# A change to a kernel

A Trainium2 kernel in raw Bass. Each change is traced through the code before it is run; then its result is given, and at the end why.

## The inputs

From the reference program:

~~~python
D_MODEL = 1024
BATCH = 1
SEQ = 256
DEPTH = 1
HEAD_DIM = 64
FOX_HEADS = 8
NSA_HEADS = 8
NSA_GROUPS = 2
NSA_HPG = NSA_HEADS // NSA_GROUPS
BRANCH_WIDTH = 512
N_BRANCH = 2
N_NSA_BRANCH = 3
ROPE_DIM = HEAD_DIM // 4
ROPE_THETA = 500000.0
Q_BLOCK = 128
CMP_LEN = 32
CMP_STRIDE = 16
CMP_HIDDEN = 2 * HEAD_DIM
SLC_LEN = 64
SLC_TOP = 16
WINDOW = 512
FORGET_BIAS_INIT = 4.0
FORCED_SCORE = 1e9
NEG_INF = -1e30
PEER_HEADS = 8
N_KEYS = 128
N_EXPERTS = N_KEYS * N_KEYS
PEER_QDIM = 256
PEER_TOPK = 16
PEER_CHUNK = 128
RMS_EPS = 1e-6
KV_WIDTH = NSA_GROUPS * HEAD_DIM
IN_SPLITS = (BRANCH_WIDTH, BRANCH_WIDTH, BRANCH_WIDTH, FOX_HEADS, BRANCH_WIDTH,
             KV_WIDTH, KV_WIDTH, KV_WIDTH, KV_WIDTH, KV_WIDTH, KV_WIDTH,
             NSA_HEADS * N_NSA_BRANCH, N_BRANCH * D_MODEL)
D_IN = sum(IN_SPLITS)
DELTA_HEAD_DIM = 128
DELTA_WIDTH = D_MODEL // 2
N_DELTA_HEADS = DELTA_WIDTH // DELTA_HEAD_DIM
SHORT_CONV = 5
CHUNK = 64
POOL_WINDOWS = (2, 4, 8, 16)
def setup_inputs(seed=0):
    out = dict(first_inputs(seed))
    for name, value in second_inputs(seed + 1).items():
        if name != "x":
            out[name + "_2"] = value
    return out
def setup_inputs(seed=0):
    import zlib
    import numpy as np
    out = dict(_drawn_inputs(seed))
    spreads = {}
    factors = {'norm_mix': 4.918,
     'fox_f_bias': 16.986,
     'nsa_cmp_pos': 7.747,
     'norm_ffn': 17.191,
     'norm_mix_w_2': 3.113,
     'head_norm_w_2': 5.809,
     'pool_scale_2': 4.03,
     'norm_ffn_w_2': 4.252,
     'norm_final_w_2': 8.081}
    for name, (base, spread) in spreads.items():
        noise = np.random.default_rng([zlib.crc32(name.encode()), seed]).standard_normal(out[name].shape)
        drawn = base * np.exp(spread * noise) if base else spread * noise
        out[name] = __import__('jax').numpy.asarray(drawn.astype(out[name].dtype))
    for name, factor in factors.items():
        out[name] = (out[name] * factor).astype(out[name].dtype)
    return out
~~~

## The kernel

This version passes the check below. Parts that the changes do not touch are left out, as marked.

~~~python
import concourse.bass as bass
from concourse import mybir
from contextlib import ExitStack
F32 = mybir.dt.float32
F32R = mybir.dt.float32r
U32 = mybir.dt.uint32
ALU = mybir.AluOpType
ACT = mybir.ActivationFunctionType
AX = mybir.AxisListType
P = 128
D = 1024
KB = D // P
S = 256
NT = S // P
HW = 1024
PW = 2048
# ... lines 17 to 21 left out
NKEYS = 128
NEXP, CAP = 16, 32
# ... lines 24 to 30 stand in the diff
    def __call__(self, ins):
        self.n += 1
        ins.then_inc(self.sem, 1)
        self.eng.wait_ge(self.sem, self.n)
class Carve:
    def __init__(self, tile):
        self.tile, self.at = tile, 0
    def __call__(self, *shape):
# ... lines 39 to 43 left out
        names = "abcd"[:len(shape)]
        if len(shape) > 1:
# ... lines 46 to 56 stand in the diff
        sync.dma_start(self.piece(g), src).then_inc(self.loaded[g % self.slots], 16)
    def arrived(self, eng, g, turn=0):
        eng.wait_ge(self.loaded[g % self.slots], 16 * (g // self.slots + 1) + 16 * turn)
def build_kernel(nc, A, out):
    ctx = ExitStack()
    with ctx:
        def sb(stack, name, shape, dt=F32):
            return stack.enter_context(nc.sbuf_tensor(name, shape, dt))
# ... lines 65 to 67 left out
        def sem(name):
            stage_sems.append(nc.alloc_semaphore(name))
            return stage_sems[-1]
# ... lines 71 to 76 left out
        h = sb(ctx, "h", [P, NT, D])
        gains = sb(ctx, "gains", [P, 4, KB])
        ss = sb(ctx, "ss", [P, 4])
# ... lines 80 to 86 stand in the diff
        chain_act, chain_dve = lasting_sem("chain_act"), lasting_sem("chain_dve")
        links = {}
# ... lines 89 to 94 left out
        T.nc, T.A, T.ctx, T.sb, T.sem, T.link, T.ps = nc, A, ctx, sb, sem, link, ps
# ... lines 96 to 101 stand in the diff
        T.stream1 = stream1
        def stream2(g):
            return A["stream2"][g]
        T.stream2 = stream2
        x_loaded = sem("x_loaded")
        with nc.Block() as block:
            @block.sync
            def _(sync):
# ... lines 110 to 116 stand in the diff
                act.dma_start(ident[:, :], A["ident"]).then_inc(consts_loaded, 16)
                act.wait_ge(consts_loaded, 32)
                act.wait_ge(x_loaded, 16)
        T.hT_stack = ExitStack()
        T.hT = sb(T.hT_stack, "hT", [P, KB, S])
        T.split_stack = ExitStack()
        split_tiles(T, T.split_stack, "first")
        mixer1(T)
        merge_and_peer(T)
        first.close()
        next_block()
        T.hT = sb(ctx, "hT2", [P, KB, S])
        second_block(T)
def split_tiles(T, stack, name):
# ... lines 131 to 137 stand in the diff
    bank_ready, bank_free = sem(f"{name}_bank_ready"), sem(f"{name}_bank_free")
# ... lines 139 to 145 stand in the diff
        xs = T.sb(stack, f"{name}_xs", [P, NT, D])
    def pieces_of(eng, body):
        done = 0
        for mode, pieces, dst, func in groups:
            loops = (pieces - 1) // 4 if per == 2 and pieces >= 8 else 0
# ... lines 151 to 157 left out
    def raw(u):
# ... lines 159 to 162 left out
    with nc.Block() as block:
        @block.sync
        def _(sync):
            refill(sync)
        @block.scalar
        def _(act):
            for t in range(NT):
                nc.scalar.activation(xs[:, t, :], h[:, t, :], ACT.Square, accum_out=ss[:, t:t + 1]).then_inc(squares_done, 1)
# ... lines 171 to 177 stand in the diff
            if n_split:
                split_high(0, 0)
                split_high(1, 0)
            for b in range(TB):
                act.wait_ge(bank_ready, b + 1)
                for kk in range(2):
                    k = 2 * b + kk
                    nc.scalar.activation(hT[:, k, :], ps[:, b, kk * S:(kk + 1) * S], ACT.Copy,
                                         scale=T.gains[:, gain, k:k + 1]).then_inc(bank_free, 1)
                if n_split:
                    act.wait_ge(bank_free, 2 * (b + 1))
                    nc.scalar.activation(T.parts[:, 0, 2 * b:2 * b + 2, :], hT[:, 2 * b:2 * b + 2, :], ACT.Copy).then_inc(h_high, 1)
            def body(group, p, n, i):
# ... lines 191 to 196 left out
                else:
# ... lines 198 to 203 stand in the diff
            dve.wait_ge(squares_done, NT)
            nc.vector.tensor_scalar(ss[:, 2:4], ss[:, 0:2], 1.0 / D, EPS, ALU.mult, ALU.add).then_inc(mean_done, 1)
            dve.wait_ge(root_done, 1)
            link(nc.vector.reciprocal(ss[:, 2:4], ss[:, 2:4]))
            for t in range(NT):
                nc.vector.tensor_scalar(xs[:, t, :], h[:, t, :], ss[:, 2 + t:3 + t], None, ALU.mult).then_inc(scaled, 1)
            def split_low(u, i):
                dve.wait_ge(w_high, i * 8 + (u + 1))
                high, low = parts_of(u)
                nc.vector.tensor_tensor(low, raw(u), high.bitcast(F32), ALU.subtract).then_inc(w_low, 1)
            if n_split:
                split_low(0, 0)
                split_low(1, 0)
                for b in range(TB):
                    dve.wait_ge(h_high, b + 1)
                    two = slice(2 * b, 2 * b + 2)
                    nc.vector.tensor_tensor(T.parts[:, 1, two, :], hT[:, two, :], T.parts[:, 0, two, :].bitcast(F32),
                                            ALU.subtract).then_inc(h_low, 1)
# ... lines 222 to 227 left out
        def _(pe):
# ... lines 229 to 239 left out
            def body(group, p, n, i):
                mode, bank = group[0], n % 4
                pe.wait_ge(bank_free, i * 4 + (KB + n - 3))
                for half in range(2):
                    g = g0 + (2 * n + half if per == 2 else n)
                    if mode == "F":
# ... lines 246 to 248 left out
                        for k in range(KB):
                            for m, (w, x) in enumerate(((wh, 0), (wl, 0), (wh, 1))):
                                last = nc.tensor.matmul(ps[:, bank, half * S:(half + 1) * S], w[:, k, :], T.parts[:, x, k, :],
                                                        start=(k == 0 and m == 0), stop=(k == KB - 1 and m == 2))
                                if k == 0 and m == 0 and (per == 2 or half == 1):
                                    last.then_inc(ring.used, 1)
# ... lines 255 to 261 stand in the diff
                            for k in range(KB):
                                last = nc.tensor.matmul(ps[:, bank, at:at + P], hT[:, k, t * P:(t + 1) * P], w[:, k, :],
                                                        start=(k == 0), stop=(k == KB - 1))
                        last.then_inc(ring.used, 1)
                    else:
                        if half == 0:
                            ring.arrived(pe, g)
                        w = ring.piece(g).rearrange("p (k c) -> p k c", k=KB)
# ... lines 270 to 272 left out
                        if half == 1:
                            last.then_inc(ring.used, 1)
            pieces_of(pe, body)
            small(pe, small_done)
# ... lines 277 to 283 stand in the diff
EARLY_GATES = 6
G_ATT = G_GATE[EARLY_GATES]
def mixer1(T):
    nc, A, ps, sem = T.nc, T.A, T.ps, T.sem
    stack = ExitStack()
    sb = lambda name, shape: T.sb(stack, name, shape)
    h, hT, ident, ring = T.h, T.hT, T.ident, T.ring1
# ... lines 291 to 307 left out
    def refill(sync):
# ... lines 309 to 313 left out
    def small(pe, done):
# ... lines 315 to 317 left out
        for t in range(NT):
            for k in range(KB):
# ... lines 320 to 329 stand in the diff
    ones_row = carve(S)
# ... lines 331 to 336 left out
    vcmp = sb("vcmp", [16, 2, DH])
# ... lines 338 to 355 stand in the diff
        pe.wait_ge(gate_low, u + 1)
        wh, wl = gate_parts(u)
        for k in range(KB):
            for m, (w, x) in enumerate(((wh, 0), (wl, 0), (wh, 1))):
                last = nc.tensor.matmul(ps[:, 7, (u % 2) * S:(u % 2 + 1) * S], w[:, k, :], T.parts[:, x, k, :],
                                        start=(k == 0 and m == 0), stop=(k == KB - 1 and m == 2))
                if k == 0 and m == 0:
                    last.then_inc(ring.used, 1)
        last.then_inc(gate_done, 1)
    def gate_keep(act, pair):
        act.wait_ge(gate_done, 2 * pair + 2)
        at = MERGE + 2 * pair
        nc.scalar.activation(proj[:, at:at + 2, :].rearrange("p b s -> p (b s)"), ps[:, 7, :], ACT.Copy).then_inc(gate_kept, 1)
    with nc.Block() as block:
        @block.sync
        def _(sync):
            for g in range(G_MIXED + RING1, G_ATT + RING1):
# ... lines 373 to 379 stand in the diff
            def rotate(j):
                b = NQ + 2 * j
                if j >= 2:
                    pe.wait_ge(rot_used, j - 1)
                nc.tensor.matmul(ps[:, j % 2, :], rot[:, :], proj[:, b:b + 2, :].rearrange("p b s -> p (b s)"),
                                 start=True, stop=True).then_inc(rot_done, 1)
            def compress(i):
                j, lh = i // 4, i % 4
                ring.arrived(pe, G_CMP[i])
                w1 = ring.piece(G_CMP[i]).rearrange("p (l c) -> p l c", l=8)
# ... lines 390 to 394 left out
                                                stop=(lh == 3 and ll >= 6), tile_position=(lo, at))
# ... lines 396 to 416 stand in the diff
                pe.wait_ge(hsum_ready, j + 1)
                for grp in range(2):
                    for par in range(2):
                        at = 64 * grp + 32 * par
# ... lines 421 to 427 stand in the diff
                                 start=True, stop=True)
            for grp in range(2):
# ... lines 430 to 450 stand in the diff
            gate_split_high(act, 3)
# ... lines 452 to 466 stand in the diff
            nc.vector.memset(kb[:, :, :, NCMP:], 0.0).then_inc(kb_ready, 1)
# ... lines 468 to 507 left out
FOX, CMP, SLC, WIN = range(4)
def attention(T, stack, proj, vtok, gates, clog, kcmp, vcmp, causal, mask_cmp, sel8,
              gate_split_high, gate_split_low, gate_unit, gate_keep):
    nc, A, ps, sem = T.nc, T.A, T.ps, T.sem
    ring = T.ring1
# ... lines 513 to 530 left out
    late = {3 * p + i: EARLY_GATES + 2 * p + i for p in range(5) for i in range(2)}
    with nc.Block() as block:
        @block.sync
        def _(sync):
            for g in range(G_ATT + RING1, G_BRANCH + RING1):
# ... lines 536 to 542 stand in the diff
            def gate(n):
                if n in late:
                    gate_unit(pe, late[n])
# ... lines 546 to 579 left out
            def values(n):
# ... lines 581 to 583 left out
                first = kind in (FOX, CMP)
                done = sum(1 for u in units[:n] if u[2] in (FOX, WIN))
# ... lines 586 to 635 left out
        def _(act):
# ... lines 637 to 644 left out
            def evacuate(n):
# ... lines 646 to 651 left out
                nc.scalar.activation(pT[0:rows, n % 2, :, 0:blocks, :], src, ACT.Copy).then_inc(pt_sb, 1)
            def output(n):
                t, hg, kind = units[n]
                if kind in (FOX, WIN):
                    act.wait_ge(values_done, n + 1)
                    nc.scalar.activation(yT[:, kind == WIN, 2 * hg:2 * hg + 2, t * P:(t + 1) * P],
                                         ps[:, 6, 0:2 * P].rearrange("p (a s) -> p a s", a=2), ACT.Copy).then_inc(out_sb, 1)
            def gate(n):
# ... lines 660 to 662 left out
                u = EARLY_GATES + 2 * p + 2
                if n % 3 == 1 and u < 16:
                    gate_split_high(act, u)
                if n % 3 == 2:
# ... lines 667 to 672 stand in the diff
def merge_and_peer(T):
    nc, A, ps, sem, ring = T.nc, T.A, T.ps, T.sem, T.ring1
    h, hT, ident = T.h, T.hT, T.ident
    arena, yT, proj = T.arena, T.yT, T.proj
    stack = ExitStack()
    UNITS = NT * HEADS
    PICKS = UNITS * TOPK
# ... lines 680 to 694 left out
    assert carve.at <= 6 * 2 * D
    xs = sc[:, 1, :, :].rearrange("p (t k) c -> p t (k c)", t=NT)
    block16 = lambda i: arena[:, 2 * D * i:2 * D * (i + 1)]
# ... lines 698 to 704 stand in the diff
    spare = T.sb(stack, "peer_slot", [P, 2 * D])
    slot_of = [block16(i) for i in range(6, 12)] + [spare[:, :]]
    AT_ONCE = len(slot_of)
    slot_of += [block16(12), block16(14), block16(15)]
    AFTER_OUT = len(slot_of)
# ... lines 710 to 716 stand in the diff
    uses, turn, before = {}, [], []
    for n in range(PICKS):
        past = uses.setdefault(place_of(n), [])
# ... lines 720 to 731 stand in the diff
        "peer_dot", "peer_gelu", "peer_coef", "peer_diag", "peer_slot_free", "peer_res"))
# ... lines 733 to 735 left out
    landed = [sem(f"peer_landed{i}") for i in range(len(slot_of))]
    xrow = lambda t: ps[:, 2 * t:2 * t + 2, :].rearrange("p b d -> p (b d)")
    tok = lambda t: slice(t * P, (t + 1) * P)
    SPREAD = range(HEADS - 3)
# ... lines 740 to 760 stand in the diff
                pool.wait_ge(idx_ready, u + 1)
                for k in range(TOPK):
                    n = u * TOPK + k
                    if before[n] is not None:
# ... lines 765 to 767 left out
                    elif place_of(n) >= AFTER_OUT:
# ... lines 769 to 775 stand in the diff
        @block.tensor
        def _(pe):
            for c in range(4):
                if c >= 2:
                    pe.wait_ge(up_used, 2 * (c - 1))
                for half in range(2):
                    g = G_BRANCH + 2 * c + half
                    ring.arrived(pe, g)
                    w = ring.piece(g).rearrange("p (k c) -> p k c", k=KB)
                    for n in range(2):
                        for k in range(4):
                            last = nc.tensor.matmul(ps[:, 2 * (c % 2) + n, half * S:(half + 1) * S], w[:, 4 * n + k, :],
# ... lines 788 to 807 stand in the diff
            def transposes(t):
                for b in range(2):
                    pe.wait_ge(scaled, 2 * t + b + 1)
                    for k in range(4):
                        last = nc.tensor.transpose(ps[:, 2 * t + b, k * P:(k + 1) * P], xs[:, t, (4 * b + k) * P:(4 * b + k + 1) * P],
# ... lines 813 to 828 left out
            def queries(u):
# ... lines 830 to 834 left out
                for k in range(KB):
                    for m, (w, x) in enumerate(((wh, 0), (wl, 0), (wh, 1))):
# ... lines 837 to 843 stand in the diff
                pe.wait_ge(sc_sb, hd)
# ... lines 845 to 850 left out
            def picks(j):
                for n in range(G * j, G * j + G):
                    t, first, last_pick = n // (PICKS // NT), n % (PICKS // NT) == 0, (n + 1) % (PICKS // NT) == 0
# ... lines 854 to 861 left out
            pe.wait_ge(wq_loaded, 32)
# ... lines 863 to 887 left out
        def _(act):
            for c in range(4):
                for n in range(2):
                    nc.scalar.activation(gate_of(c, n), gate_of(c, n), ACT.Sigmoid).then_inc(gate_open, 1)
            nc.scalar.activation(ssq[:, 12:13], ident[:, 0:1], ACT.Sqrt)
            def squares(t, b):
                act.wait_ge(res_done, 2 * t + b + 1)
# ... lines 895 to 905 left out
            def first_keep_queries(t):
                act.wait_ge(q0_ps, t + 1)
                nc.scalar.activation(qT[:, 0, :, tok(t)], ps[:, 2 + 4 * t:4 + 4 * t, 0:P], ACT.Copy).then_inc(q_sb, 1)
            def first_keep_scores(t):
                act.wait_ge(sc_ps, t + 1)
                nc.scalar.activation(sc[:, t, 0:2, :], ps[:, (7, 2)[t], 0:2 * NKEYS].rearrange("p (c k) -> p c k", c=2),
                                     ACT.Copy).then_inc(sc_sb, 1)
            def parts_high(t):
                act.wait_ge(h_act, 4 * (t + 1))
# ... lines 915 to 921 stand in the diff
            def keep_queries(hd):
                act.wait_ge(unit_done, 2 * hd)
                nc.scalar.activation(qT[:, hd % 4, :, :].rearrange("p c s -> p (c s)"), ps[:, 6 + hd % 2, :], ACT.Copy).then_inc(q_sb, 1)
            def keep_scores(hd):
                act.wait_ge(sc_ps, hd + 2)
                nc.scalar.activation(sc[:, :, 2 * hd:2 * hd + 2, :], ps[:, 2 + hd % 2, :].rearrange("p (t c k) -> p t c k", t=NT, c=2),
                                     ACT.Copy).then_inc(sc_sb, 1)
# ... lines 929 to 979 left out
        def _(dve):
            link = T.link(dve, "dve", T.chain_dve)
            for c in range(4):
                dve.wait_ge(gate_open, 2 * (c + 1))
                dve.wait_ge(ring.used, G_BRANCH + 2 * (c + 1))
                if c >= 2:
                    dve.wait_ge(merge_ready, c - 1)
                for n in range(2):
                    nc.vector.tensor_tensor(mt[:, c % 2, n, :], ps[:, 2 * (c % 2) + n, :], gate_of(c, n), ALU.mult).then_inc(up_used, 1)
                dve.wait_ge(up_used, 2 * (c + 1))
# ... lines 990 to 999 stand in the diff
                dve.wait_ge(squares_done, 2 * t + 1)
                link(nc.vector.tensor_scalar(ssq[:, 4 + t:5 + t], ssq[:, 2 * t:2 * t + 1], 1.0 / D, EPS, ALU.mult, ALU.add))
                dve.wait_ge(squares_done, 2 * t + 2)
                nc.vector.scalar_tensor_tensor(ssq[:, 6 + t:7 + t], ssq[:, 2 * t + 1:2 * t + 2], 1.0 / D, ssq[:, 4 + t:5 + t],
                                               ALU.mult, ALU.add).then_inc(mean_done, 1)
            def scale(t):
                dve.wait_ge(root_done, t + 1)
                link(nc.vector.reciprocal(ssq[:, 10 + t:11 + t], ssq[:, 8 + t:9 + t]))
                for b in range(2):
                    cols = slice(b * BANK, (b + 1) * BANK)
                    nc.vector.tensor_scalar(xs[:, t, cols], h[:, t, cols], ssq[:, 10 + t:11 + t], None, ALU.mult).then_inc(scaled, 1)
# ... lines 1011 to 1015 left out
            def parts_low(t):
                dve.wait_ge(h_high, t + 1)
                nc.vector.tensor_tensor(T.parts[:, 1, :, tok(t)], hT[:, :, tok(t)], T.parts[:, 0, :, tok(t)].bitcast(F32),
                                        ALU.subtract).then_inc(h_low, 1)
            def split_low(u):
                dve.wait_ge(w_high, u - 1)
                high, low = parts_of(u)
                nc.vector.tensor_tensor(low, raw(u), high.bitcast(F32), ALU.subtract).then_inc(w_low, 1)
# ... lines 1024 to 1052 left out
            def places(u):
# ... lines 1054 to 1136 left out
def norm_tokens(T, name, sync_extra):
    nc, A, ps, sem, h, ss = T.nc, T.A, T.ps, T.sem, T.h, T.ss
    stack = ExitStack()
    gain = T.sb(stack, f"{name}_gain", [P, D])
# ... lines 1141 to 1143 left out
    with nc.Block() as block:
        @block.sync
        def _(sync):
            sync.dma_start(gain[:, :], A[name]).then_inc(gain_loaded, 16)
            sync_extra(sync)
        @block.scalar
        def _(act):
            for t in range(NT):
                nc.scalar.activation(junk[:, :], h[:, t, :], ACT.Square, accum_out=ss[:, t:t + 1]).then_inc(squares, 1)
                act.wait_ge(squares, t + 1)
            act.wait_ge(mean, 1)
            nc.scalar.activation(ss[:, 2:4], ss[:, 2:4], ACT.Sqrt).then_inc(root, 1)
        @block.vector
        def _(dve):
            link = T.link(dve, "dve", T.chain_dve)
            dve.wait_ge(squares, NT)
            nc.vector.tensor_scalar(ss[:, 2:4], ss[:, 0:2], 1.0 / D, EPS, ALU.mult, ALU.add).then_inc(mean, 1)
            dve.wait_ge(root, 1)
            link(nc.vector.reciprocal(ss[:, 2:4], ss[:, 2:4]))
            dve.wait_ge(gain_loaded, 16)
            for t in range(NT):
                nc.vector.scalar_tensor_tensor(h[:, t, :], h[:, t, :], ss[:, 2 + t:3 + t], gain[:, :], ALU.mult,
                                               ALU.mult).then_inc(normed, 1)
    stack.close()
class ExpertRing:
    def __init__(self, arena, loaded, used):
        self.buf = arena[:, 0:RING3 * PW].rearrange("p (n c) -> p n c", n=RING3)
        self.loaded, self.used = loaded, used
    def piece(self, i):
        place = i % RING3
        if place < RING2:
            place = (place + G2_EXP) % RING2
        return self.buf[:, place, :]
    def arrived(self, eng, i, pair=0):
        eng.wait_ge(self.loaded[i % RING3], 16 * (i // RING3 + 1) + pair * (16 * PAIR // RING3))
# ... lines 1179 to 1181 left out
PER = 3 * KB
PAIR = 2 * PER
LEVELS = 6
# ... lines 1185 to 1191 stand in the diff
        for g in range(RING2):
            ring.issue(sync, g, A["stream2"][g])
    norm_tokens(T, "norm_final", start_ring)
    stack = ExitStack()
    sb = lambda name, *shape: T.sb(stack, name, [P, *shape])
    high_c = Carve(high)
# ... lines 1198 to 1202 left out
    xs = more(NT, D)
# ... lines 1204 to 1223 left out
    c2 = sem("second_consts")
    def refill(sync):
# ... lines 1226 to 1229 left out
    def small(pe, done):
# ... lines 1231 to 1242 left out
    T.low = T.sb(stack, "low", [P, 4 * PW])
# ... lines 1244 to 1380 left out
    nc, A, ps, sem = T.nc, T.A, T.ps, T.sem
    h, ident, ring = T.h, T.ident, T.ring2
# ... lines 1383 to 1439 left out
        def _(pool):
            pool.wait_ge(eg_ready, 4)
            for d in range(2):
                for t in range(NT):
                    col = 63 if d == 0 else 0
                    ends = eg[:, :, d, t, :].rearrange("p c (h s) -> p c h s", h=DHEADS)[:, :, :, col]
                    last = nc.gpsimd.tensor_copy(egl[:, t, d, :, :], ends)
            last.then_inc(egl_ready, 1)
            for b in range(4):
                rows = eg[:, :, b % 2, b // 2, :].rearrange("p c (h s) -> p h c s", h=DHEADS)
                cols = slice((b // 2) * P, (b // 2 + 1) * P)
                nc.gpsimd.tensor_tensor(grp(qdec, b).rearrange("p h (c s) -> p h c s", c=2),
                                        qkT[:, 0, :, cols].rearrange("p h (c s) -> p h c s", c=2), rows, ALU.mult)
        @block.scalar
        def _(act):
            for d in range(2):
                act.wait_ge(d2_in, d + 1)
                nc.scalar.activation(side(qkm, d), side(qkm, d), ACT.Exp).then_inc(d2_ready, 1)
            for n in range(4):
                d, ch = n // 2, n % 2
                act.wait_ge(row_ps, 2 + n + 1)
                nc.scalar.activation(eg[:, ch, d, :, :].rearrange("p t s -> p (t s)"), ps[:, 2 * ch + d, :], ACT.Exp).then_inc(eg_ready, 1)
            act.wait_ge(scal_sb, 1)
            nc.scalar.activation(scal[:, 2, :], scal[:, 2, :], ACT.Exp).then_inc(scal_exp, 1)
            nc.scalar.activation(scal[:, 4, :], scal[:, 0, :], ACT.Exp).then_inc(scal_exp, 1)
# ... lines 1465 to 1498 left out
        def _(pool):
            for n in range(STEPS):
                lev, b = n // 4, n % 4
                if n >= 2:
                    pool.wait_ge(p_ps, n - 1)
                if 2 <= n < 6:
                    pool.wait_ge(x_done, xs_after(n - 2))
                nc.gpsimd.tensor_tensor(alt(n), own(at, b), masks[:, b % 2, lev, :].unsqueeze(1).broadcast_to([P, 4, CH]),
                                        ALU.mult).then_inc(alt_ready, 1)
                if 12 <= n < 16:
                    g = n - 12
                    nc.gpsimd.tensor_tensor(grp(kdec, g), tok2[:, 0, g // 2, :, :],
                                            scal[:, 2, 4 * g:4 * g + 4].unsqueeze(2).broadcast_to([P, 4, P]), ALU.mult)
# ... lines 1512 to 1550 left out
        def _(act):
            for n in range(4, STEPS):
                act.wait_ge(p_ps, n + 1)
                if n >= 6:
                    act.wait_ge(xx_ps, n - 5)
                nc.scalar.activation(pb(n), bank_own(n % 2), ACT.Copy).then_inc(p_sb, 1)
# ... lines 1557 to 1695 left out
        def _(act):
            for b in range(4):
                act.wait_ge(wu_ps, 2 * b + 1)
                both = ps[:, 3 * (b % 2):3 * (b % 2) + 2, 0:DHEADS * CH].rearrange("p a (h c) -> p h a c", h=DHEADS)
                nc.scalar.activation(grp(wT, b).rearrange("p h (a c) -> p h a c", a=2), both, ACT.Copy).then_inc(w_sb, 1)
            for n, (st, d) in enumerate(steps):
                c, u0, cols, t, half = place(st, d)
                act.wait_ge(o_ps, n + 1)
                nc.scalar.activation(od[:, d, :, c * CH:(c + 1) * CH], ps[:, 4 + d, 0:S].rearrange("p (h s) -> p h s", h=4),
                                     ACT.Copy).then_inc(o_sb, 1)
            act.wait_ge(on_ms, 1)
            nc.scalar.activation(orn[:, :], orn[:, :], ACT.Sqrt).then_inc(on_rt, 1)
# ... lines 1708 to 1710 left out
        def _(sync):
            for i in range(RING2):
                sync.wait_ge(ring.used, G2_EXP - RING2 + i + 1)
                sync.dma_start(T.expert_ring.piece(i), A["experts_in"][0, i // KB, i % KB]).then_inc(T.expert_ring.loaded[i], 16)
        @block.tensor
        def _(pe):
            for c in range(4):
                ring.arrived(pe, G2_OUT + c)
                w = ring.piece(G2_OUT + c).rearrange("p (k c) -> p k c", k=KB)
                for t in range(NT):
                    for k in range(KB):
                        last = nc.tensor.matmul(ps[:, c, t * S:(t + 1) * S], oT[:, k, t * P:(t + 1) * P], w[:, k, :],
                                                start=(k == 0), stop=(k == KB - 1))
                last.then_inc(ring.used, 1)
        @block.vector
        def _(dve):
            for c in range(4):
                dve.wait_ge(ring.used, G2_OUT + c + 1)
                x = h[:, :, 256 * c:256 * (c + 1)]
                nc.vector.tensor_tensor(x, x, ps[:, c, :].rearrange("p (t c) -> p t c", t=NT), ALU.add).then_inc(res2, 1)
    stack.close()
    experts(T)
def experts(T):
    nc, A, ps, sem = T.nc, T.A, T.ps, T.sem
    h, hT, ident, ring = T.h, T.hT, T.ident, T.expert_ring
# ... lines 1736 to 1738 left out
    xs = low_c(NT, D)
# ... lines 1740 to 1746 left out
    sb = lambda name, *shape: T.sb(stack, name, [P, *shape])
# ... lines 1748 to 1757 left out
    c3 = sem("expert_consts")
    def refill(sync):
# ... lines 1760 to 1763 left out
    def small(pe, done):
# ... lines 1765 to 1808 left out
        def _(act):
            act.wait_ge(ex_sub, 1)
            nc.scalar.activation(probs[:, :, :], probs[:, :, :], ACT.Exp).then_inc(ex_exp, 1)
            nc.scalar.activation(xs_parts[:, 0, :, :], xs[:, :, :], ACT.Copy).then_inc(xs_high, 1)
            for k in range(KB):
                act.wait_ge(xg_ps, k + 1)
                nc.scalar.activation(xg[:, k, :], ps[:, k % 4, :], ACT.Copy, scale=T.gains[:, 3, k:k + 1]).then_inc(xg_sb, 1)
        @block.gpsimd
        def _(pool):
            pool.wait_ge(xs_high, 1)
            nc.gpsimd.tensor_tensor(xs_parts[:, 1, :, :], xs[:, :, :], xs_parts[:, 0, :, :].bitcast(F32), ALU.subtract).then_inc(xs_low, 1)
# ... lines 1820 to 1843 left out
    o_normed, out_ps = [sem(f"fin_normed{t}") for t in range(NT)], sem("fin_out_ps")
    used = lambda n, e: e * PER + n
# ... lines 1846 to 1964 left out
        def _(pool):
            pool.wait_ge(o_gain, 16)
            for half in range(2):
                cols_h = slice(half * BANK, (half + 1) * BANK)
                pool.wait_ge(h_ready, 2 * half + 2)
                nc.gpsimd.tensor_tensor(gained[:, cols_h], h[:, 1, cols_h], gain_f[:, cols_h], ALU.mult).then_inc(o_gained, 1)
    stack.close()
    expert_stack.close()
def host_arrays(inputs):
# ... lines 1974 to 2008 left out
    small = np.zeros((KB, P, 160), f32)
# ... lines 2010 to 2104 left out
~~~

## The check

Each version is built for the chip and then run in the instruction-level simulator with its race detector on. The run must end, and the outputs must be finite and agree with the reference within bounds. A version can fail by a data race, a semaphore race, a deadlock, NaN or inf, wrong values, a read of memory that it has not written, or a refusal by the build. The simulator fills memory that was never written with NaN and refuses most reads of bytes that still belong to an earlier tile.

## Change 1, to the kernel above

~~~diff
--- before.py
+++ after.py
@@ -24,7 +24,7 @@
 EPS = 1e-6
 NEG = -1e30
 SCALE = DH ** -0.5
-RING1, RING2, RING3 = 4, 8, 16
+RING1, RING2, RING3 = 8, 8, 16
 class Link:
     def __init__(self, eng, sem, n=0):
         self.eng, self.sem, self.n = eng, sem, n
@@ -46,11 +46,10 @@
             part = part.rearrange(f"p ({' '.join(names)}) -> p {' '.join(names)}", **dict(zip(names, shape)))
         return part
 class Ring:
-    def __init__(self, buf, slots, loaded, used):
-        self.buf, self.slots, self.loaded, self.used = buf, slots, loaded, used
-        self.issued = 0
+    def __init__(self, places, loaded, used):
+        self.places, self.slots, self.loaded, self.used = places, len(places), loaded, used
     def piece(self, g):
-        return self.buf[:, g % self.slots, :]
+        return self.places[g % self.slots]
     def issue(self, sync, g, src, turn=0):
         if g >= self.slots:
             sync.wait_ge(self.used, g - self.slots + 1 + turn * self.slots)
@@ -80,7 +79,9 @@
         ps = ctx.enter_context(nc.psum_tensor("ps", [P, 8, BANK], F32))
         arena = sb(ctx, "arena", [P, NKEYS * S])
         first = ExitStack()
-        ring1 = Ring(sb(first, "ring1", [P, RING1, HW]), RING1, [sem(f"ring1_loaded{i}") for i in range(RING1)], sem("ring1_used"))
+        ring1_tile = sb(first, "ring1", [P, 4, HW])
+        ring1 = Ring([ring1_tile[:, i, :] for i in range(4)] + [arena[:, (28 + i) * HW:(29 + i) * HW] for i in range(RING1 - 4)],
+                     [sem(f"ring1_loaded{i}") for i in range(RING1)], sem("ring1_used"))
         ring3_sems = [lasting_sem(f"ring3_loaded{i}") for i in range(RING3)], lasting_sem("ring3_used")
         ring2_sems = [lasting_sem(f"ring2_loaded{i}") for i in range(RING2)], lasting_sem("ring2_used")
         consts_loaded = sem("consts_loaded")
@@ -96,6 +97,7 @@
         T.chain_act, T.chain_dve = chain_act, chain_dve
         T.ident, T.h, T.gains, T.ss = ident, h, gains, ss
         T.out, T.arena = out, arena
+        T.ring1_tile = ring1_tile
         T.ring1, T.ring2_sems, T.ring3_sems = ring1, ring2_sems, ring3_sems
         def stream1(g):
             return A["stream1"][g]
@@ -110,7 +112,6 @@
                 sync.dma_start(h[:, :, :], A["x"].rearrange("(t p) d -> p t d", p=P)).then_inc(x_loaded, 16)
                 for g in range(RING1):
                     ring1.issue(sync, g, stream1(g))
-                ring1.issued = RING1
             @block.scalar
             def _(act):
                 act.dma_start(gains[:, :, :], A["gains"]).then_inc(consts_loaded, 16)
@@ -131,7 +132,7 @@
     r = lambda n, shape: stack.enter_context(T.nc.sbuf_tensor(f"{name}_{n}", [P, *shape], F32R))
     T.parts = r("h_parts", (2, KB, S))
     T.w_parts = r("w_parts", (2, 2, HW))
-def front(T, name, gain, ring, g0, groups, small, refill, xs=None):
+def front(T, name, gain, ring, g0, groups, small, refill, xs=None, late_gates=None):
     nc, ps, hT, h, ss = T.nc, T.ps, T.hT, T.h, T.ss
     sem = T.sem
     squares_done, mean_done, root_done, scaled = (sem(f"{name}_{s}") for s in ("squares", "mean", "root", "scaled"))
@@ -139,7 +140,7 @@
     small_done = sem(f"{name}_small_done")
     h_high, h_low, w_high, w_low, unit_done = (sem(f"{name}_{s}") for s in ("h_high", "h_low", "w_high", "w_low", "unit_done"))
     TB = 4
-    per = 2 if ring.slots == RING1 else 1
+    per = 2 if ring is T.ring1 else 1
     n_split = sum(g[1] for g in groups if g[0] == "F")
     stack = ExitStack()
     if xs is None:
@@ -171,7 +172,7 @@
             act.wait_ge(mean_done, 1)
             nc.scalar.activation(ss[:, 2:4], ss[:, 2:4], ACT.Sqrt).then_inc(root_done, 1)
             def split_high(u, i):
-                ring.arrived(act, g0 + (u if per == 2 else u // 2), i * 2)
+                ring.arrived(act, g0 + (u if per == 2 else u // 2), i)
                 if u >= 2:
                     act.wait_ge(unit_done, i * 8 + (u - 1))
                 nc.scalar.activation(parts_of(u)[0], raw(u), ACT.Copy).then_inc(w_high, 1)
@@ -198,6 +199,14 @@
                     act.wait_ge(ring.used, g0 + per * (n + 1))
                 nc.scalar.activation(dst[:, i * 4 + p, :], ps[:, n % 4, :], func).then_inc(bank_free, 1)
             pieces_of(act, body)
+            if late_gates:
+                late_gates[0](act, 0)
+                late_gates[0](act, 1)
+        @block.gpsimd
+        def _(pool):
+            if late_gates:
+                late_gates[1](pool, 0)
+                late_gates[1](pool, 1)
         @block.vector
         def _(dve):
             link = T.link(dve, "dve", T.chain_dve)
@@ -255,7 +264,7 @@
                         last.then_inc(unit_done, 1)
                         continue
                     if per == 2:
-                        ring.arrived(pe, g, i * 2)
+                        ring.arrived(pe, g, i)
                         w = raw(2 * n + half)
                         for t in range(NT):
                             at = t * S + half * P
@@ -277,7 +286,7 @@
     stack.close()
     return small_done
 FQ, FK, NQ, KSL, KWN, KC, VC, MERGE = 0, 4, 8, 12, 14, 16, 17, 18
-MIXED = ("c0 c1 m0 c2 c3 m1 c4 c5 m2 c6 c7 m3 m4 m5 m6 m7 m8 m9 m10 m11 m12 m13 m14 m15").split()
+MIXED = ("m0 c0 c1 m1 c2 c3 c4 c5 m2 c6 c7 m3 m4 m5 m6 m7 m8 m9 m10 m11 m12 m13 m14 m15").split()
 G_MIXED, G_BRANCH, G_OUT, G_WQ, G_PEER = 24, 48, 56, 64, 80
 G_CMP = [G_MIXED + MIXED.index(f"c{i}") for i in range(8)]
 G_GATE = [G_MIXED + MIXED.index(f"m{i}") for i in range(16)]
@@ -320,10 +329,22 @@
                 last = nc.tensor.matmul(ps[:, 5, t * 24:(t + 1) * 24], hT[:, k, t * P:(t + 1) * P],
                                         small_w[:, k, P:P + 24], start=(k == 0), stop=(k == KB - 1))
         last.then_inc(done, 1)
+    gate_high, gate_low, gate_done, gate_kept = [sem(f"merge_{n}") for n in ("high", "low", "done", "kept")]
+    gate_raw = lambda u: ring.piece(G_GATE[u]).rearrange("p (k c) -> p k c", k=KB)
+    gate_parts = lambda u: [T.w_parts[:, u % 2, a, :].rearrange("p (k c) -> p k c", k=KB) for a in range(2)]
+    def gate_split_high(act, u):
+        ring.arrived(act, G_GATE[u])
+        if u >= 2:
+            act.wait_ge(gate_done, u - 1)
+        nc.scalar.activation(gate_parts(u)[0], gate_raw(u), ACT.Copy).then_inc(gate_high, 1)
+    def gate_split_low(pool, u):
+        pool.wait_ge(gate_high, u + 1)
+        high, low = gate_parts(u)
+        nc.gpsimd.tensor_tensor(low, gate_raw(u), high.bitcast(F32), ALU.subtract).then_inc(gate_low, 1)
     pieces = lambda t, a, b: t[:, 2 * a:2 * b, :].rearrange("p (n c) s -> p n (c s)", c=2)
     vdst = vtok[:, :, :, :].rearrange("p n t c -> p n (t c)")
     front(T, "mix", 0, ring, 0, [("F", 9, pieces(proj, 0, 9), ACT.Copy),
-                                 ("T", 3, vdst, ACT.Copy)], small, refill, xs=T.arena[:, -NT * D:].rearrange("p (t d) -> p t d", t=NT))
+                                 ("T", 3, vdst, ACT.Copy)], small, refill, xs=T.arena[:, 20 * D:22 * D].rearrange("p (t d) -> p t d", t=NT), late_gates=(gate_split_high, gate_split_low))
     gates = sb("gates", [P, NT, 24])
     clog = carve(2, S)
     ft = carve(4, S)
@@ -338,18 +359,6 @@
     rot_done, rot_used, kb_ready, hid_ps, hid_ready = (sem(n) for n in ("rot_done", "rot_used", "kb_ready", "hid_ps", "hid_ready"))
     hsum_ready = sem("hsum_ready")
     kc_ps, kc_sb, kcr_ps, fz_ready, fe_ready, gates_ready = (sem(n) for n in ("kc_ps", "kc_sb", "kcr_ps", "fz_ready", "fe_ready", "gates_ready"))
-    gate_high, gate_low, gate_done, gate_kept = [sem(f"merge_{n}") for n in ("high", "low", "done", "kept")]
-    gate_raw = lambda u: ring.piece(G_GATE[u]).rearrange("p (k c) -> p k c", k=KB)
-    gate_parts = lambda u: [T.w_parts[:, u % 2, a, :].rearrange("p (k c) -> p k c", k=KB) for a in range(2)]
-    def gate_split_high(act, u):
-        ring.arrived(act, G_GATE[u])
-        if u >= 2:
-            act.wait_ge(gate_done, u - 1)
-        nc.scalar.activation(gate_parts(u)[0], gate_raw(u), ACT.Copy).then_inc(gate_high, 1)
-    def gate_split_low(pool, u):
-        pool.wait_ge(gate_high, u + 1)
-        high, low = gate_parts(u)
-        nc.gpsimd.tensor_tensor(low, gate_raw(u), high.bitcast(F32), ALU.subtract).then_inc(gate_low, 1)
     def gate_unit(pe, u):
         if u >= 2 and u % 2 == 0:
             pe.wait_ge(gate_kept, u // 2)
@@ -373,7 +382,7 @@
                 ring.issue(sync, g, T.stream1(g))
         @block.gpsimd
         def _(pool):
-            for u in range(EARLY_GATES + 2):
+            for u in range(2, EARLY_GATES + 1):
                 gate_split_low(pool, u)
         @block.tensor
         def _(pe):
@@ -396,21 +405,20 @@
                 last.then_inc(ring.used, 1)
             rotate(0)
             rotate(1)
+            gate_unit(pe, 0)
             pe.wait_ge(kb_ready, 5)
             compress(0)
             compress(1)
-            gate_unit(pe, 0)
-            rotate(2)
             compress(2)
             compress(3)
             gate_unit(pe, 1)
-            rotate(3)
+            rotate(2)
             compress(4)
             compress(5)
-            gate_unit(pe, 2)
             compress(6)
             compress(7)
-            gate_unit(pe, 3)
+            rotate(3)
+            gate_unit(pe, 2)
             pe.wait_ge(fz_ready, 1)
             pe.wait_ge(gates_ready, 1)
             for j in range(2):
@@ -421,7 +429,7 @@
                         last = nc.tensor.matmul(ps[:, 4 + j, 16 * grp:16 * grp + NCMP], hsum[:, j, :],
                                                 ident[:, at:at + NCMP], start=(par == 0), stop=(par == 1))
                 last.then_inc(hid_ps, 1)
-            gate_unit(pe, 4)
+            gate_unit(pe, 3)
             pe.wait_ge(hid_ready, 4)
             for grp in range(2):
                 nc.tensor.matmul(ps[:, 6, 16 * grp:16 * grp + NCMP], w2[:, 0, :], hid[:, 0, grp, 0:NCMP],
@@ -430,21 +438,20 @@
                 last = nc.tensor.matmul(ps[0:NCMP, 6, P + DH * grp:P + DH * (grp + 1)], hid[:, 1, grp, 0:NCMP],
                                         w2[:, 1, 0:DH], start=True, stop=True)
             last.then_inc(kc_ps, 1)
-            gate_unit(pe, 5)
+            gate_unit(pe, 4)
             pe.wait_ge(kc_sb, 1)
             nc.tensor.matmul(ps[:, 0, 0:32], rot[:, :], kc_raw[:, :, :].rearrange("p g n -> p (g n)"),
                              start=True, stop=True).then_inc(kcr_ps, 1)
+            gate_unit(pe, 5)
         @block.scalar
         def _(act):
             link = T.link(act, "act", T.chain_act)
-            gate_split_high(act, 0)
             nc.scalar.activation(gates[:, :, :], ps[:, 5, 0:48].rearrange("p (t c) -> p t c", t=NT), ACT.Sigmoid).then_inc(gates_ready, 1)
+            gate_split_high(act, 2)
             act.wait_ge(fz_ready, 1)
             link(nc.scalar.activation(ft[:, 2, :], ft[:, 0, :], ACT.Abs))
             link(nc.scalar.activation(ft[:, 2, :], ft[:, 2, :], ACT.Exp, scale=-1.0))
             nc.scalar.activation(ft[:, 2, :], ft[:, 2, :], ACT.Ln, bias=1.0).then_inc(fe_ready, 1)
-            gate_split_high(act, 1)
-            gate_split_high(act, 2)
             act.wait_ge(ring.used, G_CMP[3] + 1)
             nc.scalar.activation(hsum[:, 0, :], ps[:, 2, 0:P], ACT.Copy).then_inc(hsum_ready, 1)
             gate_keep(act, 0)
@@ -452,15 +459,13 @@
             act.wait_ge(ring.used, G_CMP[7] + 1)
             nc.scalar.activation(hsum[:, 1, :], ps[:, 3, 0:P], ACT.Copy).then_inc(hsum_ready, 1)
             gate_split_high(act, 4)
-            gate_keep(act, 1)
-            gate_split_high(act, 5)
             for j in range(2):
                 act.wait_ge(hid_ps, j + 1)
                 for grp in range(2):
                     nc.scalar.activation(hid[:, j, grp, 0:NCMP], ps[:, 4 + j, 16 * grp:16 * grp + NCMP], ACT.Gelu).then_inc(hid_ready, 1)
+            gate_keep(act, 1)
+            gate_split_high(act, 5)
             gate_split_high(act, 6)
-            gate_keep(act, 2)
-            gate_split_high(act, 7)
         @block.vector
         def _(dve):
             link = T.link(dve, "dve", T.chain_dve)
@@ -536,7 +541,7 @@
                 ring.issue(sync, g, T.stream1(g))
         @block.gpsimd
         def _(pool):
-            for u in range(EARLY_GATES + 2, 16):
+            for u in range(EARLY_GATES + 1, 16):
                 gate_split_low(pool, u)
         @block.tensor
         def _(pe):
@@ -667,6 +672,8 @@
                     gate_keep(act, u // 2 - 1)
                     if u < 16:
                         gate_split_high(act, u + 1)
+            gate_keep(act, EARLY_GATES // 2 - 1)
+            gate_split_high(act, EARLY_GATES + 1)
             stages(exps, None, evacuate, output, also=gate)
     stack.close()
     T.yT, T.proj = yT, proj
@@ -698,7 +705,7 @@
     merged = block16(12).rearrange("p (k s) -> p k s", k=KB)
     mt = block16(13).rearrange("p (a n s) -> p a n s", a=2, n=2)
     first_wq = block16(13).rearrange("p (u k c) -> p u k c", u=2, k=KB)
-    out_kept = arena[:, 2 * D * 14:].rearrange("p (c k n) -> p c k n", c=4, k=KB)
+    late_ring = Ring([T.ring1_tile[:, i, :] for i in range(4)], [sem(f"wq_loaded{i}") for i in range(4)], sem("wq_used"))
     gain = T.sb(stack, "ffn_gain", [P, D])
     iota16 = T.sb(stack, "iota16", [P, TOPK])
     ssq = T.sb(stack, "ffn_ss", [P, 16])
@@ -710,7 +717,7 @@
     slot_of += [block16(13), hT[:, :, :].rearrange("p k s -> p (k s)")]
     EARLY = len(slot_of)
     slot_of += [block16(0), block16(1)]
-    slot_of += [ring.buf[:, 2 * i:2 * i + 2, :].rearrange("p a c -> p (a c)") for i in range(2)]
+    slot_of += [T.ring1_tile[:, 2 * i:2 * i + 2, :].rearrange("p a c -> p (a c)") for i in range(2)]
     GROWN = 7 * EARLY
     place_of = lambda n: n % EARLY if n < GROWN else (n - GROWN) % len(slot_of)
     slot = lambda n: slot_of[place_of(n)]
@@ -720,12 +727,11 @@
         before.append(past[-1] if past else None)
         past.append(n)
         turn.append(len(past))
-    RG_OUT, RG_WQ = G_BRANCH + 8, G_BRANCH + 12
-    raw = lambda u: ring.piece(RG_WQ + u - 2).rearrange("p (k c) -> p k c", k=KB)
+    raw = lambda u: late_ring.piece(u - 2).rearrange("p (k c) -> p k c", k=KB)
     parts_of = lambda u: [T.w_parts[:, u % 2, a, :].rearrange("p (k c) -> p k c", k=KB) for a in range(2)]
     gate_of = lambda c, n: proj[:, MERGE + 8 * n + 2 * c:MERGE + 8 * n + 2 * c + 2, :].rearrange("p b s -> p (b s)")
-    up_used, merge_ready, gate_open, out_loaded, out_ps, res_done = (sem(n) for n in (
-        "up_used", "merge_ready", "gate_open", "out_loaded", "out_ps", "res_done"))
+    up_used, merge_ready, gate_open, out_ps, res_done = (sem(n) for n in (
+        "up_used", "merge_ready", "gate_open", "out_ps", "res_done"))
     peer_consts, subk_loaded, wq_loaded, sc_ps, sc_sb, idx_ready, max_ready, exp_done = (sem(n) for n in (
         "peer_consts", "peer_subk", "first_wq", "key_sc_ps", "key_sc_sb", "peer_idx", "peer_max", "peer_exp"))
     dot_done, gelu_done, coef_ready, diag_ready, slot_free, peer_res = (sem(n) for n in (
@@ -740,21 +746,18 @@
     with nc.Block() as block:
         @block.sync
         def _(sync):
-            for c in range(4):
-                sync.dma_start(out_kept[:, c, :, :].rearrange("p k n -> p (k n)"), T.stream1(G_OUT + c)).then_inc(out_loaded, 16)
             for i in range(2):
                 sync.dma_start(subk[:, HEADS * i:HEADS * (i + 1), :], A["subkeys"][:, i]).then_inc(subk_loaded, 16)
             sync.dma_start(gain[:, :], A["norm_ffn"]).then_inc(peer_consts, 16)
             sync.dma_start(iota16[:, :], A["iota16"]).then_inc(peer_consts, 16)
-            for g in range(G_BRANCH + RING1, RG_OUT):
+            for g in range(G_OUT, G_WQ):
                 ring.issue(sync, g, T.stream1(g))
-            for g in range(RG_OUT, RG_WQ):
-                ring.issue(sync, g, T.stream1(G_OUT + 4 + g - RG_OUT))
             sync.wait_ge(merge_ready, 4)
             for u in range(2):
                 sync.dma_start(first_wq[:, u, :, :].rearrange("p k c -> p (k c)"), T.stream1(G_WQ + u)).then_inc(wq_loaded, 16)
+            sync.wait_ge(ring.used, G_OUT + 4)
             for u in range(2, WQ):
-                ring.issue(sync, RG_WQ + u - 2, T.stream1(G_WQ + u))
+                late_ring.issue(sync, u - 2, T.stream1(G_WQ + u))
         @block.gpsimd
         def _(pool):
             for u in range(UNITS):
@@ -769,7 +772,7 @@
                         pool.wait_ge(q0_ps, 2)
                         pool.wait_ge(h_low, 2)
                     elif place_of(n) >= AT_ONCE:
-                        pool.wait_ge(ring.used, RG_WQ)
+                        pool.wait_ge(ring.used, G_WQ)
                     nc.gpsimd.indirect_dma_start(slot(n), None, A["peer"],
                                                  bass.IndirectOffsetOnAxis(ap=idx[:, u % 3, k:k + 1], axis=0)
                                                  ).then_inc(landed[place_of(n)], 16)
@@ -788,20 +791,16 @@
                                                     yT[:, n, k, :], start=(k == 0), stop=(k == 3))
                     last.then_inc(ring.used, 1)
             pe.wait_ge(merge_ready, 4)
-            pe.wait_ge(out_loaded, 64)
             def project(t):
                 for c in range(8):
                     if t == NT - 1 and c == 4:
                         pe.wait_ge(sc_sb, 1)
-                    if c < 4:
-                        w = out_kept[:, c, :, :]
-                    else:
-                        ring.arrived(pe, RG_OUT + c - 4)
-                        w = ring.piece(RG_OUT + c - 4).rearrange("p (k c) -> p k c", k=KB)
+                    ring.arrived(pe, G_OUT + c)
+                    w = ring.piece(G_OUT + c).rearrange("p (k c) -> p k c", k=KB)
                     for k in range(KB):
                         last = nc.tensor.matmul(ps[:, 4 + 2 * t + c // 4, (c % 4) * P:(c % 4 + 1) * P], merged[:, k, tok(t)],
                                                 w[:, k, :], start=(k == 0), stop=(k == KB - 1))
-                    if t == NT - 1 and c >= 4:
+                    if t == NT - 1:
                         last.then_inc(ring.used, 1)
                     elif c % 4 == 3:
                         last.then_inc(out_ps, 1)
@@ -837,7 +836,7 @@
                         last = nc.tensor.matmul(ps[:, 6 + hd % 2, half * S:(half + 1) * S], w[:, k, :], T.parts[:, x, k, :],
                                                 start=(k == 0 and m == 0), stop=(k == KB - 1 and m == 2))
                         if k == 0 and m == 0:
-                            last.then_inc(ring.used, 1)
+                            last.then_inc(late_ring.used, 1)
                 last.then_inc(unit_done, 1)
             def scores(hd):
                 pe.wait_ge(q_sb, hd + 2)
@@ -915,7 +914,7 @@
                 act.wait_ge(h_dve, 4 * (t + 1))
                 nc.scalar.activation(T.parts[:, 0, :, tok(t)], hT[:, :, tok(t)], ACT.Copy).then_inc(h_high, 1)
             def split_high(u):
-                ring.arrived(act, RG_WQ + u - 2)
+                late_ring.arrived(act, u - 2)
                 if u >= 4:
                     act.wait_ge(unit_done, u - 3)
                 nc.scalar.activation(parts_of(u)[0], raw(u), ACT.Copy).then_inc(w_high, 1)
@@ -990,10 +989,10 @@
                 nc.vector.tensor_tensor(merged[:, 2 * c:2 * c + 2, :].rearrange("p b s -> p (b s)"),
                                         mt[:, c % 2, 0, :], mt[:, c % 2, 1, :], ALU.add).then_inc(merge_ready, 1)
             def residual(t, b):
-                if t == NT - 1 and b == 1:
-                    dve.wait_ge(ring.used, RG_WQ)
+                if t == NT - 1:
+                    dve.wait_ge(ring.used, G_OUT + 4 * (b + 1))
                 else:
-                    dve.wait_ge(out_ps, 2 * t + b + 1)
+                    dve.wait_ge(out_ps, b + 1)
                 x = h[:, t, b * BANK:(b + 1) * BANK]
                 nc.vector.tensor_tensor(x, x, ps[:, 4 + 2 * t + b, :], ALU.add).then_inc(res_done, 1)
             def mean(t):
@@ -1185,7 +1184,7 @@
 def second_block(T):
     nc, A, ps, sem = T.nc, T.A, T.ps, T.sem
     h, hT, ident = T.h, T.hT, T.ident
-    ring = T.ring2 = Ring(T.arena[:, 0:RING2 * PW].rearrange("p (n c) -> p n c", n=RING2), RING2, *T.ring2_sems)
+    ring = T.ring2 = Ring([T.arena[:, i * PW:(i + 1) * PW] for i in range(RING2)], *T.ring2_sems)
     high = T.arena[:, RING2 * PW:]
     T.expert_ring = ExpertRing(T.arena, *T.ring3_sems)
     def start_ring(sync):
~~~

### Trace

1. The diff, in order.
- `RING1` goes from 4 to 8. `Ring` takes a list of places; slots 0-3 are `ring1_tile`, slots 4-7 are arena columns 28*1024 to 32*1024.
- `front` passes turn `i` instead of `i * 2`, tests `ring is T.ring1`, and adds late gate splits 0 and 1 on act and pool.
- `MIXED` is reordered, and with it `G_CMP` and `G_GATE`. The gate helpers move above `front`; `xs` moves to arena 20*D to 22*D.
- The mixer block reorders gate units and compressions on PE, splits and keeps on act, and pool runs u=2..6.
- Attention: pool starts at 7, and act first does `gate_keep(2)` and `gate_split_high(7)`.
- Merge: `out_kept` goes, output weights come through `ring`, query weights through `late_ring`; the waits on `ring.used`, `out_ps` and `late_ring.used` change.
- `second_block` builds its ring from a list.

2. Ring geometry. The arena has 128*256 = 32768 columns, so slots 4-7 end exactly at its end (blocks 14 and 15). The old `xs` lay there and has been moved. Whether mixer or attention tiles occupy those blocks is in left-out lines. SBUF does not grow.

3. Loop turns in `front`. One trip of four F pieces uses 8 ring pieces, formerly two turns of four slots and now one turn of eight. `16 * turn` with `turn=i` therefore adds 16 per trip. F has 9 pieces, loops = 2, and n=8 starts at g=16: slot 0, count 48. This agrees. `refill` is left out.

4. Late gate splits in `front`. Do splits 0 and 1 overwrite `w_parts` while PE still reads it for F units? Act reaches them after every `body`, and the final T evacuations wait for `ring.used` increments from T matmuls. Matmuls complete in program order, so the F matmuls are finished. The pool half waits on `gate_high`. This closes. m0 is g=24 (slot 0) and m1 is g=27 (slot 3).

5. `MIXED` against PE order. `issue` reuses slot g % 8 once `used >= g - 7`. That is a count, so it is safe only if pieces are consumed in stream order, or if the piece being replaced has already been read.
Stream: m0=24, c0=25, c1=26, m1=27, c2=28, c3=29, c4=30, c5=31, m2=32, c6=33, c7=34, m3=35, m4=36, m5=37, m6=38.
PE: `gate_unit(pe, 0)`, c0 c1 c2 c3, `gate_unit(pe, 1)`, c4 c5 c6 c7, `rotate(3)`, `gate_unit(pe, 2)`, then units 3, 4, 5.
`used` after each: m0 25, c0 26, c1 27, c2 28, c3 29, m1 30, c4 31, c5 32, c6 33, c7 34, m2 35, m3 36.
The former orders on both sides agreed: c0 c1 m0 c2 c3 m1 c4 c5 m2 c6 c7 m3.

6. First disagreement, m1. Slot 3 gets g=35 at `used >= 28`, when c2 rather than m1 has been consumed. Is m1's raw data still needed? Its only readers are split_high(1) and split_low(1), both done in `front`'s block; PE's gate unit reads `gate_parts`, not the raw piece. Given the block boundary, this one closes.

7. Second disagreement, m2. Slot 0 holds g=32. g=40 also maps to slot 0 and is in the mixer's own loop `range(G_MIXED + RING1, G_ATT + RING1)` = 32..45. It is issued at `used >= 33`, reached when c6 is consumed, while m2 counts only as 35. m2 is read in this same block: act's `gate_split_high(act, 2)`, then pool's `gate_split_low` for u=2, which reads `gate_raw(u)` after `gate_high >= 3`.
Does anything make PE's c6 follow the pool read? Before c6, PE waits for `gate_low >= 1`, `kb_ready >= 5`, `gate_low >= 2` in `gate_unit(pe, 1)`, `rot_used` in `rotate(2)`, and arrivals of the c pieces. `gate_low >= 3` is first awaited in `gate_unit(pe, 2)`, after c7. The sync engine waits only on `used`. So DMA g=40 and the pool's read of slot 0 have no order between them on the printed waits.

8. Could a hidden chain close it? The DVE lines 468-507 are left out; if DVE awaited `fe_ready` before releasing `kb_ready` or `rot_used`, act's split_high(2) would precede c6, as it stands earlier on act. That chain would still not include the pool's subtraction, which comes after `gate_high` and is reported only by `gate_low`. Five of `compress`'s lines are left out (390-394, around its matmul); a gate wait there cannot be excluded but nothing printed suggests one.

9. The writes themselves. Without such a chain, g=32 and g=40 are two DMAs into one slot, and PE has not awaited g=32. Both raise `loaded[0]`, on which act waits for 80; the Trainium skill's DMA page warns that two in-flight DMAs on one semaphore can meet a wait early. Whether that is a semaphore race too is not settled here; the pool read does not depend on it.

10. Remaining mixer counts. From m3 on, stream and PE order agree again: g=43 needs 36, after m3. c6 (slot 1) is replaced by g=41 at 34, after c7, and c7 by g=42 at 35; both are safe. Act's `hsum` waits, 30 and 35, come after c3 and c7. No cycle appears: `gate_unit(2)` needs `gate_low` 3 and `gate_kept` 1, both before act's wait for 35. `gate_unit(4)` needs `gate_kept` 2, and `gate_keep(act, 1)` follows the Gelus that PE has already fed with both `hid_ps` increments.

11. Attention. `gate_keep(2)` needs `gate_done` 6, reached by unit 5 in the mixer; unit 6 needs `gate_kept` 3, which this keep supplies. Pool's u=7 awaits act's split 7. This is consistent.

12. Merge. Attention issues up to 55, merge 56..63, slots 0-7. For t=0 `out_ps` reaches 2 and residuals wait 1 and 2; for t=1 they wait `ring.used` 60 and 64. `late_ring` starts after 60, when slots 0-3 are consumed. Gathers into blocks 12, 14 and 15 wait for 64. These hold; the later gathers into `ring1_tile` use a left-out wait.

13. Forecast: the fault is the refill of slot 0 by g=40 against pool's read of m2, because the reuse count presumes an order that PE no longer follows. The race detector is expected to report unordered accesses to SBUF first; the semaphore race on `loaded[0]` ranks second, and a pass would need an unseen wait.

Verdict before the run: it fails with a data race (chance of passing: 17 in 100).

### Result

The version failed with a data race.

~~~text
RaceCondition: Single-core race (core 0)
WRITE(ring1) without proper synchronization with prior op READ(ring1) which is Pool instruction #8, but this WRITE is only synchronized with Pool instructions through #7. The current op is SDMA packets on HWDGE queue of SP (qSPDynamicHW) engines 0,1,2,3,4,5,6,7,8,9,10,11,12,13,14,15 (#51 on engine 0).
Prior Instruction I-837 :  PL TensorTensor wait:S[merge_high]>=3 out=[dt.float32r@first_w_parts_set+1024:[[4096, 128], [1, 1024]]] in=[dt.float32@ring1_set:[[4096, 128], [1, 1024]], dt.float32@first_w_parts_set:[[4096, 128], [1, 1024]]] op=AluOpType.subtract  update:S[merge_low]++1
Current Instruction I-823 :  SP DMACopy wait:S[ring1_used]>=33 out=[dt.float32@ring1_set:[[4096, 128], [1, 1024]]] in=[dt.float32@in_stream1_set+5242880:[[1024, 128], [1, 1024]]] queue=qSPDynamicHW mode=Copy oob_is_err=True cce_op=AluOpType.bypass single_packet=False ant_dge_precooked=True  update:S[ring1_loaded0]+=16
~~~

## Trying a fix

Step 7 found it: the write is I-823 at ring1_used>=33, g=40 into slot 0, and Pool's I-837 at merge_high>=3 is the raw read of m2. Unit 2 must therefore be consumed before c6, as `MIXED` has it, keeping `rotate(3)` ahead of it.

~~~diff
--- before.py
+++ after.py
@@ -416,8 +416,8 @@
             compress(4)
             compress(5)
+            rotate(3)
+            gate_unit(pe, 2)
             compress(6)
             compress(7)
-            rotate(3)
-            gate_unit(pe, 2)
             pe.wait_ge(fz_ready, 1)
             pe.wait_ge(gates_ready, 1)
~~~

Count 33 now comes from unit 2's first matmul, behind `gate_low` 3 and so behind Pool's read; c6 and c7 give 34 and 35, matching `hsum`'s wait. Unit 2 needs `gate_kept` 1, which depends on c3, unit 1 and `fz_ready`, not on c6; keeping `rotate(3)` first adds no likely wait cycle. The m1 inversion stays closed by the block boundary. Left-out tenants of the new arena slots remain the main risk, so a pass is likelier than not. Chance of passing: 73 in 100.

The patched version passed the check.

The patch cures the fault: the refill at count 33 now follows Pool's read. It gives up compressing c4 to c7 in one run, part of the change's order on PE. "Must therefore be consumed before c6" is too strong, since a PE wait on `gate_low` 3 before c6 would also order the read. The m1 inversion remains behind the block boundary. The patched version was not run on a chip.

## Why change 1 failed

`ring.issue` frees a slot by count: `sync.wait_ge(self.used, g - self.slots + 1 + turn * self.slots)`. That is sound for a piece only if its readers are done when the count comes up. The rule comes from the code. Before the change, stream and PE consumed in one order, so the count that freed a gate piece came from its own unit, behind that unit's wait on `gate_low`.

On a chip (not run) the DMA could overwrite the weights during the subtraction, because engines are ordered only through semaphores, as the Trainium skill's architecture page says.

The trace in hindsight. The forecast was right, and step 7 decided it. Step 8 left open whether unseen `compress` lines order the Pool read; the message settles that neither they nor the DVE lines do. The semaphore race on `ring1_loaded0` raised in step 9 is not what the message reports, and it is doubtful even for the failing version, since c6 waits for g=33, which is issued after g=32 on the same queue. In the patched version, g=40 is issued only after act has awaited g=32, through `gate_high`, `gate_low` and unit 2. Step 6 holds: the m1 inversion was left in place and the patched version passed. Step 2 left the occupants of arena blocks 14 and 15 to left-out lines; the patched version passes with the same places. Step 3 could not see `refill`.

To carry over. When a change reorders a stream or its consumers over a ring freed by a running count, list both orders with slot and count, and check that each refill is ordered, by its count or by something else such as a block boundary, after every reader of the piece it replaces, including readers on engines other than the one that counts.
